# A change to a kernel

A Trainium2 kernel in raw Bass. Each change is traced through the code before it is run; then its result is given, and at the end why.

## The inputs

From the reference program:

~~~python
D_MODEL = 1024
BATCH = 1
SEQ = 256
DEPTH = 2
RMS_EPS = 1e-6
Q_BLOCK = 128
MLA_HEADS = 4
MLA_NOPE = 64
MLA_ROPE = 32
MLA_V = 64
MLA_Q_LORA = 256
MLA_KV_LORA = 128
MLA_WIDTH = MLA_HEADS * MLA_V
ROPE_THETA = 10000.0
GDN_HEADS = 4
GDN_DK = 128
GDN_DV = 128
GDN_CONV = 4
GDN_CHUNK = 64
GDN_WIDTH = GDN_HEADS * GDN_DV
MOBA_HEADS = 4
MOBA_DH = 64
MOBA_BLOCK = 256
MOBA_TOPK = 3
MOBA_WIDTH = MOBA_HEADS * MOBA_DH
T5_BUCKETS = 32
T5_MAX_DIST = 2048
MIX_WIDTH = MLA_WIDTH + GDN_WIDTH + MOBA_WIDTH
IN_SIZES = (
    MLA_Q_LORA, MLA_KV_LORA, MLA_ROPE, MLA_WIDTH,
    GDN_HEADS * GDN_DK, GDN_HEADS * GDN_DK, GDN_WIDTH, GDN_WIDTH,
    GDN_HEADS, GDN_HEADS,
    MOBA_WIDTH, MOBA_WIDTH, MOBA_WIDTH, MOBA_WIDTH,
)
IN_COLS = sum(IN_SIZES)
DEPTH_2 = 4
N_MIXERS = 3
PLE_DIM = 256
D_FF = 2816
EPS = 1e-6
HG_HEADS = 8
HG_DK = D_MODEL // HG_HEADS
HG_DV = D_MODEL // HG_HEADS
HG_CHUNK = 64
ML_HEADS = 4
ML_DQK = D_MODEL // 2 // ML_HEADS
ML_DV = D_MODEL // ML_HEADS
def setup_inputs(seed=0):
    out = dict(first_inputs(seed))
    for name, value in second_inputs(seed + 1).items():
        if name != "x":
            out[name + "_2"] = value
    return out
def setup_inputs(seed=0):
    import zlib
    import numpy as np
    out = dict(_drawn_inputs(seed))
    spreads = {}
    factors = {'norm_w': 3.719,
     'mla_q_norm': 8.0,
     'mla_kv_norm': 8.0,
     'gdn_norm_w': 6.54,
     'hg_lower_bounds_2': 2.766,
     'hg_g_norm_2': 4.325,
     'ml_norm_2': 7.71,
     'sw_q_norm_2': 8.0,
     'sw_k_norm_2': 8.0,
     'sw_sinks_2': 178.112}
    for name, (base, spread) in spreads.items():
        noise = np.random.default_rng([zlib.crc32(name.encode()), seed]).standard_normal(out[name].shape)
        drawn = base * np.exp(spread * noise) if base else spread * noise
        out[name] = __import__('jax').numpy.asarray(drawn.astype(out[name].dtype))
    for name, factor in factors.items():
        out[name] = (out[name] * factor).astype(out[name].dtype)
    return out
~~~

## The kernel

This version passes the check below. Parts that the changes do not touch are left out, as marked.

~~~python
import numpy as np
from contextlib import ExitStack
import concourse.bass as bass
from concourse import mybir
F32 = mybir.dt.float32
F32R = mybir.dt.float32r
ALU = mybir.AluOpType
ACT = mybir.ActivationFunctionType
AX = mybir.AxisListType
P = 128
S = 256
TT = S // P
D = 1024
KD = D // P
# ... lines 15 to 30 left out
    def up(self):
        self.n += 1
        return self.sem, 1
# ... lines 34 to 36 left out
    def made(self, back=0):
        return self.sem, max(self.n - back, 0)
    def at(self, value):
        return self.sem, value
class Kernel:
# ... lines 42 to 44 left out
        self.used = 0
# ... lines 46 to 65 left out
    def lo(self, dve, c, i=0):
# ... lines 67 to 72 left out
    def hi_for(self, act, c):
        self.hi(act, c + AHEAD)
# ... lines 75 to 115 left out
        self.at, self.parts = 0, {}
# ... lines 117 to 122 left out
class Norm:
    def __init__(self, k, gain, squares=KD):
        self.k, self.gain = k, gain
# ... lines 126 to 131 left out
        self.b, self.hi, self.lo, self.free = b, k.xh[b], k.xl[b], k.read_until[b]
# ... lines 133 to 144 left out
    def square(self, act, m, at):
        act.wait_ge(*at)
        act.activation(self.k.xn[:, m, :], self.k.x[:, m, :], ACT.Square).then_inc(self.k("square_made").sem, 1)
    def fold(self, dve):
        k, xn = self.k, self.k.xn
        dve.wait_ge(*k("square_made").at(self.squares))
        dve.tensor_tensor(xn[:, 0:4, :], xn[:, 0:4, :], xn[:, 4:8, :], ALU.add).then_inc(*k("square_step").up())
        dve.wait_ge(*k("square_step").made())
        dve.tensor_tensor(xn[:, 0:2, :], xn[:, 0:2, :], xn[:, 2:4, :], ALU.add).then_inc(*k("square_step").up())
        dve.wait_ge(*k("square_step").made())
        dve.tensor_tensor(xn[:, 0, :], xn[:, 0, :], xn[:, 1, :], ALU.add).then_inc(*k("squares_folded").up())
    def fold_step(self, dve, n):
        fold_six(self.k, dve, n, self.k.xn, self.k("square_made").at(self.squares - KD + (4, 6, 6)[n]), "squares_folded")
    def made(self):
        self.k.take(self.b, self.h0, self.l0, 1)
        self.k.summed = self.tiles, self.k("square_made").at(self.squares)
# ... lines 161 to 172 left out
def norm(k, gain, ahead=False):
    block = k.block
    t = Norm(k, gain, squares=2)
    adds, at, late = k.adds, k.x_at, k.late
    xn, x = k.xn, k.x
# ... lines 178 to 180 left out
    def _(act):
        for m in range(KD):
            t.split_hi(act, m, at[m])
        for j in range(2):
            act.activation(half(xn, j), half(x, j), ACT.Square).then_inc(squares.sem, 1)
# ... lines 186 to 201 left out
class Inner:
    def __init__(self, k, gain, outer):
        self.k, self.gain = k, gain
# ... lines 205 to 207 left out
        def _(dve):
            dve.tensor_tensor(k.both_gains[:, :], gain, outer, ALU.mult).then_inc(*k("both_gains_ready").up())
# ... lines 210 to 292 left out
def ffn(k):
    block = k.block
# ... lines 295 to 315 left out
    def _(pe):
# ... lines 317 to 326 left out
        def first():
# ... lines 328 to 331 left out
            def high(j):
# ... lines 333 to 429 left out
    k.inner = None
# ... lines 431 to 439 left out
    before = xr.made()
# ... lines 441 to 465 left out
def ple(k, layer, next_gain):
    block = k.block
    c0 = k.used
    xr, pl = k("x_ready"), k("p_lo_ready")
    gate, prod = k("ple_gate_ready"), k("ple_gated")
# ... lines 471 to 483 left out
    after = [xr.at(x0 + m + 1) for m in range(KD)]
    @block.tensor
    def _(pe):
# ... lines 487 to 511 left out
        for m in range(2, KD):
            k.wait_chunk(pe, gc(m))
            pe.wait_ge(*(gate.at(g0 + m - 2) if m > 2 else k("misc_free").made()))
# ... lines 515 to 524 left out
    def _(act):
# ... lines 526 to 529 left out
        for m in range(KD):
# ... lines 531 to 533 left out
            act.activation(k.s[:, m % 2, :], out(m), ACT.Sigmoid).then_inc(*gate.up())
# ... lines 535 to 544 left out
    def _(dve):
# ... lines 546 to 549 left out
        for m in range(KD):
# ... lines 551 to 556 left out
            dve.wait_ge(*gate.at(g0 + m + 1))
# ... lines 558 to 577 left out
    def _(act):
        act.wait_ge(*k("logits_ready").made())
        act.dma_start(k.p_all[:, :, :, :], io["p"]).then_inc(*k("p_loaded").up_dma())
# ... lines 581 to 594 left out
    k.xn = k.sb("xn", [P, KD, S])
# ... lines 596 to 604 left out
    k.inner = None
# ... lines 606 to 625 left out
    k.ps_acc = ctx.enter_context(nc.psum_tensor("ps_acc", [P, 4, 2 * S], F32))
# ... lines 627 to 632 left out
    k.block = ctx.enter_context(nc.Block())
    return k
def start(k, io):
    block = k.block
# ... lines 637 to 659 left out
    def _(act):
        act.dma_start(k.vec[:, :], io["vec"]).then_inc(*k("gains_loaded").up_dma())
        x_half(act, 0)
# ... lines 663 to 670 left out
def first_norm(k, gain):
    block = k.block
    t = Norm(k, gain, squares=2)
    at, squares = k.x_at, k("square_made")
    @block.scalar
    def _(act):
# ... lines 677 to 684 left out
        for j in range(2):
            half = slice(4 * j, 4 * j + 4)
            act.activation(k.xn[:, half, :], k.x[:, half, :], ACT.Square).then_inc(squares.sem, 1)
# ... lines 688 to 700 left out
    def _(pe):
        pe.wait_ge(*k("ones_ready").made())
        for _ in range(WARM):
            pe.matmul(k.ps_misc[:, 0:P], k.ones[:, :], k.ones[:, :], start=True, stop=True)
    t.made()
CONSTS = {}
# ... lines 707 to 711 left out
    at = sum(p.shape[1] for p in _parts)
# ... lines 713 to 751 left out
def con(k, name, a=0, b=None):
    lo, hi = CONSTS[name]
# ... lines 754 to 756 left out
def project(k, tiles, kt=KD, first=False, scaled=True, with_rstd=False, side=False, again=False, beside=None, before=None, banks=None, later=False, hi_done=False, within=None, alone=0):
    block, made, up = tools(k)
# ... lines 759 to 770 left out
    s0 = sc.n
    order = [t for t in range(len(tiles)) if scaled and tiles[t][0] != "mul"]
    def reads(engine, eng, split):
        for t, (who, rows, width, work) in enumerate(tiles):
# ... lines 775 to 791 left out
            if engine == "dve" and who == "mul":
# ... lines 793 to 798 left out
                ins.then_inc(*up("product_read_dve"))
# ... lines 800 to 803 left out
            if who == engine:
                if scaled:
                    eng.wait_ge(*sc.at(s0 + order.index(t) + 1))
# ... lines 807 to 818 left out
        def _(dve):
            reads("dve", dve, k.lo_for)
        @block.scalar
        def _(act):
            reads("act", act, k.hi_for)
    else:
        @block.scalar
        def _(act):
            reads("act", act, k.hi_for)
        @block.vector
        def _(dve):
            reads("dve", dve, k.lo_for)
# ... lines 831 to 908 left out
    k.used += n
    if banks:
        return [read[t] for t in range(n)]
    for t in range(n):
        if first and t in (2, 3):
            k.acc_by.append(read[t])
# ... lines 915 to 921 left out
def project_rows(k, dst, cols, wide):
    block, made, up = tools(k)
    c0, per, N = k.used, CH // cols, min(cols, 2 * S)
# ... lines 925 to 928 left out
    def _(act):
        for c in range(n):
            k.hi_for(act, c0 + c)
# ... lines 932 to 948 left out
    def _(dve):
# ... lines 950 to 955 left out
        ins.then_inc(*up("product_read_dve"))
    if not wide:
        k.gu_taken(b, made("product_read_dve"))
        k.slot = 1 - b
    k.used += n
class OutProjection:
    def __init__(self, k, next_gain, inner=None):
        self.k, self.next_gain, self.inner = k, next_gain, inner
        self.at, self.begun, self.banks, self.left, self.c0 = {}, set(), None, [], None
    def split(self, pair):
        self.split_hi(pair)
        self.split_lo(pair)
    def split_hi(self, pair):
        k = self.k
        if not self.at:
            self.b = b = 1 - k.cur
            self.hi, self.lo, self.free = k.xh[b], k.xl[b], k.read_until[b]
        hi, tiles = self.hi, slice(2 * pair, 2 * pair + 2)
        y_at, first = k.y_at[pair], not self.at
        @k.block.scalar
        def _(act):
            if first and self.free:
                act.wait_ge(*k.chunk_done.at(self.free))
            act.wait_ge(*y_at)
            act.activation(hi[:, tiles, :], k.xn[:, tiles, :], ACT.Copy).then_inc(*k("xn_hi_ready").up())
        self.at[pair] = k("xn_hi_ready").made(), None
    def split_lo(self, pair):
        k, hi, lo = self.k, self.hi, self.lo
        tiles, hi_at = slice(2 * pair, 2 * pair + 2), self.at[pair][0]
        @k.block.vector
        def _(dve):
            dve.wait_ge(*hi_at)
            dve.tensor_tensor(lo[:, tiles, :], k.xn[:, tiles, :], hi[:, tiles, :], ALU.subtract)\
               .then_inc(*k("xn_lo_ready").up())
        self.at[pair] = hi_at, k("xn_lo_ready").made()
    def place(self, banks, left=()):
        self.banks, self.left, self.c0 = list(banks), list(left), self.k.used
# ... lines 993 to 1002 left out
    def units(self, pe, n):
        k = self.k
        now, self.left = self.left[:n], self.left[n:]
        for t, j in now:
# ... lines 1007 to 1009 left out
            k.products(pe, self.bank(t), (self.c0 + t) % NS, j * P, P, self.hi[:, j, :], self.lo[:, j, :], first, False)
    def finish(self, pairs):
        k, c0 = self.k, self.c0
        assert not self.left and k.used == c0
        k.read_until[k.cur] = c0
        k.cur, k.xn_hi, k.xn_lo = self.b, self.hi, self.lo
        pr = k("product_read_dve")
        x0 = pr.n
        at = [pr.at(x0 + m + 1) for m in range(KD)]
        pr.n += KD
        nxt, inner = Norm(k, self.next_gain), self.inner
        hi, lo = self.hi, self.lo
        @k.block.tensor
        def _(pe):
            for pair in pairs:
                pe.wait_ge(*self.at[pair][0])
                for j in (2 * pair, 2 * pair + 1):
                    for t in range(4):
                        k.with_hi(pe, self.bank(t), (c0 + t) % NS, j * P, P, hi[:, j, :], self.begin(pe, t))
                pe.wait_ge(*self.at[pair][1])
                for t in range(4):
                    for j in (2 * pair, 2 * pair + 1):
                        done = pair == pairs[-1] and j % 2 == 1
                        mm = k.with_lo(pe, self.bank(t), (c0 + t) % NS, j * P, P, lo[:, j, :], done)
                        if done:
                            mm.then_inc(k.chunk_done.sem, 1)
            for t in range(4, KD):
                k.wait_chunk(pe, c0 + t)
                pe.wait_ge(*at[t - 4])
                for j in range(KD):
                    mm = k.products(pe, self.bank(t), (c0 + t) % NS, j * P, P, hi[:, j, :], lo[:, j, :], j == 0, j == KD - 1)
                mm.then_inc(k.chunk_done.sem, 1)
        def x_parts(act, m):
            nxt.split_hi(act, m, at[m])
            nxt.square(act, m, at[m])
            if inner:
                inner.square(act, m)
        @k.block.scalar
        def _(act):
            for t in range(KD):
                if t < KD - 2:
                    k.hi_for(act, c0 + t)
                if t:
                    x_parts(act, t - 1)
                if t == KD - 2:
                    k.hi_for(act, c0 + t)
            x_parts(act, KD - 1)
            k.hi_for(act, c0 + KD - 1)
        def fold(dve, n):
            nxt.fold_step(dve, n)
            if inner:
                inner.fold_step(dve, n)
        @k.block.vector
        def _(dve):
            k.lo_for(dve, c0)
            for t in range(KD):
                dve.wait_ge(*k.chunk_done.at(c0 + t + 1))
                dve.tensor_tensor(k.x[:, t, :], k.x[:, t, :], self.bank(t), ALU.add).then_inc(pr.sem, 1)
                if t:
# ... lines 1069 to 1075 stand in the diff
            nxt.split_lo(dve, KD - 1)
            fold(dve, 2)
            k.lo_for(dve, c0 + KD - 1)
        k.used += KD
        k.x_at = at
        nxt.made()
        k.inner = inner
        return at[4:]
class Attention:
    def __init__(self, k, n, q, kk, v, scale, bias, gate, y0, slopes=None, sink=None):
        self.k, self.q, self.kk, self.v, self.scale, self.bias = k, q, kk, v, scale, bias
        self.gate, self.y0, self.slopes, self.sink = gate, y0, slopes, sink
        A, H = k.arena, 4
# ... lines 1089 to 1095 left out
    def scores(self):
        block, made, up = tools(self.k)
        for tq in range(2):
            K = P * (tq + 1)
# ... lines 1100 to 1110 left out
    def weights(self):
        block, made, up = tools(self.k)
        for tq in range(2):
            K = P * (tq + 1)
# ... lines 1115 to 1117 left out
            def _(dve):
                dve.wait_ge(*self.scores_at[tq])
                dve.wait_ge(*made("transposed"))
                if self.slopes is None:
# ... lines 1122 to 1131 left out
                if self.sink is not None:
# ... lines 1133 to 1138 left out
            def _(act):
                act.wait_ge(*made("row_max_ready"))
                if self.sink is not None:
# ... lines 1142 to 1147 left out
    def values(self, fill=((), (), ())):
        k = self.k
        block, made, up = tools(k)
        H = 4
        pt0, pt1 = self.pt0, self.pt1
        for tq in range(2):
# ... lines 1154 to 1156 left out
            def _(dve):
                dve.wait_ge(*self.exp_at[tq])
                if self.sink is not None:
# ... lines 1160 to 1165 left out
            if fill[tq]:
                fill[tq]()
# ... lines 1168 to 1194 left out
        copier = block.scalar if self.gate is None else block.vector
        @copier
        def _(eng):
            eng.wait_ge(*made("transposed"))
            misc = k.ps_misc[:, :].rearrange("p (h t) -> p h t", h=H)
            if self.gate is None:
# ... lines 1201 to 1203 left out
        pt1_at = made("misc_free" if self.gate is not None else "pt1_ready")
        if fill[2]:
            fill[2]()
# ... lines 1207 to 1218 left out
        def _(eng):
            eng.wait_ge(*made("heads_ready"))
            heads = k.ps_sum[:, :].rearrange("p (m t) -> p m t", m=2)
            y = k.xn[:, self.y0:self.y0 + 2, :]
            if self.gate is None:
                eng.activation(y, heads, ACT.Copy).then_inc(*up("y_ready"))
            else:
                eng.wait_ge(*made("gate_ready"))
                eng.tensor_tensor(y, heads, self.gate, ALU.mult).then_inc(*up("y_ready"))
        k.y_at[self.y0 // 2] = made("y_ready")
def t5_bias(k, io):
    block, made, up = tools(k)
# ... lines 1231 to 1233 left out
    def _(pool):
        pool.wait_ge(*made("t5_one"))
        pool.wait_ge(*made("t5_table_loaded"))
        pool.wait_ge(*made("latent_spread"))
        pool.tensor_copy(rep.rearrange("p (h r) -> p h r", h=4), k.t5[0:33, :].unsqueeze(2).to_broadcast([33, 4, 32]))            .then_inc(*up("t5_rep"))
    @block.tensor
    def _(pe):
        pe.wait_ge(*made("t5_rep"))
        k.acc_free(pe)
        pe.matmul(k.ps_acc[:, 0, :], rep, con(k, "t5_hot")[0:33, :],
                  start=True, stop=True).then_inc(*up("t5_rows"))
    @block.vector
    def _(dve):
        dve.wait_ge(*made("t5_rows"))
        dve.tensor_copy(rows, k.ps_acc[:, 0, :]).then_inc(*up("acc_read"))
# ... lines 1249 to 1257 left out
def moba_keys(kz, m):
    def work(act, ps):
        act.activation(kz[0:64, 2 * m, :], ps[0:64, 0:S], ACT.Copy)
        return act.activation(kz[64:128, 2 * m + 1, :], ps[64:128, 0:S], ACT.Copy)
    return work
def first_layer(k, v, out, meanwhile=None, between=None):
    if meanwhile is not None:
        first_norm(k, v[:, 0:8])
    block, made, up = tools(k)
    H, TAPS, G = 4, 4, 8
    buf, ident = k.arena.buf, con(k, "ident")
    at = lambda a, n, w=S: buf[:, a:a + n * w].rearrange("p (m t) -> p m t", m=n)
# ... lines 1270 to 1272 left out
    mq, kz, mv, mgate = at(4240, 2), at(4752, 4), at(5776, 2), at(6288, 2)
    kh, qh, v_mla, gate = at(6800, 4), at(7824, 4), at(8848, 2), at(9360, 2)
    roots = k.latent_col[:, :]
    misc, cq, sq, t1 = buf[:, 9872:10128], at(10128, 3), at(10896, 3), at(11664, 4)
    rs, raw = buf[:, 12688:13200], at(14980, 2, S + 4)
    k.arena.clear()
    k.arena.parts.update(att_columns0=buf[:, 4192:4216], logit0_0=buf[:, 10128:10640], logit0_1=buf[:, 10640:11664],
                         pt0=buf[:, 11664:12688], pt1=buf[:, 12688:13200])
# ... lines 1281 to 1286 left out
    latent_gain, conv_w, gain, a_log, dt_bias = v[:, 8:11], v[:, 11:59], v[:, 59:60], v[:, 60:64], v[:, 64:68]
    cos, sin = con(k, "rope")[64:96, :], con(k, "rope")[96:128, :]
    tap, cd = k("first_tap_ready"), k("conv_ready")
    light = lambda dst: ("mul", False, P, dst)
# ... lines 1291 to 1310 left out
    def run(*named, later=False, hi_done=False, within=None):
        taps, plain = {}, []
        for i, (_, t) in enumerate(named):
            if isinstance(t, int):
                taps[i] = (t, convs[0] % 2, tap.n + 1)
                plain.append(light(raw[:, convs[0] % 2, 3:3 + S]))
                convs[0] += 1
                tap.n += 1
            else:
                plain.append(t)
        def before(dve, i):
            if i in taps and tap_end[taps[i][1]]:
                dve.wait_ge(*tap_end[taps[i][1]])
        def beside(eng, engine, i, read):
            if i not in taps:
                return
            t, b, n = taps[i]
# ... lines 1328 to 1339 left out
        c = k.used
        at = project(k, plain, beside=beside, before=before, banks=[bank(b) for b, _ in named], later=later,
                     hi_done=hi_done, within=within)
        for (b, _), w in zip(named, at):
            taken(b, w)
        if not later:
            return at
        def rest(dve, lo=True, taps=True):
            for i in range(len(plain)):
                if lo:
                    k.lo_for(dve, c + i)
                if taps:
# ... lines 1352 to 1356 left out
        def _(act):
            act.wait_ge(*last)
            act.activation(flat(qkv[:, first:end, :]), flat(qkv[:, first:end, :]), ACT.Silu).then_inc(*up("conv_silu_ready"))
    @block.gpsimd
    def _(pool):
        pool.wait_ge(*made("heads_ready"))
        pool.wait_ge(*made("y_ready"))
        pool.memset(raw[:, :, 0:3], 0.0)
        pool.memset(kz, 0.0).then_inc(*up("kz_zero"))
    project(k, [light(cq[:, m, :]) for m in range(3)], first=True, with_rstd=True,
            alone=4 if meanwhile is None else KD)
    c0 = k.used
# ... lines 1369 to 1378 left out
    k.used += 1
    @block.scalar
    def _(act):
        k.hi_for(act, c0)
        act.wait_ge(*made("product_read_dve"))
        act.activation(sq, cq, ACT.Square).then_inc(*up("square_ready"))
        act.preload_act_table_set("natural_log_exp_and_others")
    @block.vector
    def _(dve):
        k.lo_for(dve, c0)
        dve.wait_ge(*k.chunk_done.at(c0 + 1))
        dve.wait_ge(*made("kz_zero"))
        dve.tensor_tensor(misc, k.ps_acc[:, 0, 0:S], k.rstd[:, :], ALU.mult).then_inc(*up("acc_read"))
    run(("g0", 4))
# ... lines 1393 to 1420 left out
    def _(pool):
# ... lines 1422 to 1424 left out
        pool.tensor_copy(rs.rearrange("p (n c) -> p n c", n=4), roots.unsqueeze(2).to_broadcast([P, 4, P]))\
            .then_inc(*up("latent_spread"))
    run(("g1", light(gate[:, 0, :])))
# ... lines 1428 to 1454 left out
    left = [run(("g0", 5), later=True)]
    @block.vector
    def _(dve):
        dve.wait_ge(*k("latent_rows").at(k("latent_rows").n + 1))
        for m in range(3):
            ins = dve.scalar_tensor_tensor(out=sq[:, m, :], in0=cq[:, m, :], scalar=latent_gain[:, m:m + 1],
                                           in1=k.ps_sum[:, (m // 2) * S:(m // 2 + 1) * S], op0=ALU.mult, op1=ALU.mult)
        ins.then_inc(*up("latent_ready"))
        left[0](dve, taps=False)
    @block.tensor
    def _(pe):
        pe.wait_ge(*made("latent_spread"))
        for n in range(4):
            mm = pe.transpose(k.ps_sum[:, n * P:(n + 1) * P], rs[:, n * P:(n + 1) * P], ident)
        mm.then_inc(*up("latent_rows"))
    @block.scalar
# ... lines 1471 to 1486 stand in the diff
        dve.wait_ge(*gate_step.made())
        dve.scalar_tensor_tensor(out=view(g), in0=view(g), scalar=-1.0, in1=g8[:, 8, 0:4].unsqueeze(1).to_broadcast([P, 2, 4]),
# ... lines 1489 to 1496 stand in the diff
    psk = k.ps_acc[:, 2:4, :].rearrange("p j (h t) -> p (j h) t", h=2)
    ps_v, v_free = bank("s1")
    @block.tensor
    def _(pe):
        pe.wait_ge(*made("latent_lo_ready"))
        k.acc_free(pe)
        k.wait_chunk(pe, c1)
        for h in range(H):
            for j in range(2):
                mm = k.products(pe, psq[:, h, :], c1 % NS, j * 512 + h * P, P, k.lat_hi[:, j, :], k.lat_lo[:, j, :],
                                False, j == 1, start=(j == 0 and h % 2 == 0))
# ... lines 1508 to 1523 left out
    k.used += 2
    @block.scalar
    def _(act):
        k.hi_for(act, c1)
        act.wait_ge(*k.chunk_done.at(c1 + 1))
        act.activation(qh[0:64, :, :], psq[0:64, :, :], ACT.Copy)
        k.hi_for(act, c1 + 1)
# ... lines 1531 to 1546 left out
    def _(act):
        act.wait_ge(*made("kz_zero"))
    run(("g0", light(mq[:, 1, :])))
    left = [run(("g1", ("act", False, P, moba_keys(kz, 0))), later=True)]
    @block.tensor
    def _(pe):
        pe.wait_ge(*made("keys_ready"))
    att = Attention(k, 0, lambda h, tq: qh[0:96, h, tq * P:(tq + 1) * P], lambda h, K: kh[0:96, h, 0:K],
                    lambda kt, h: v_mla[:, kt, h * 64:(h + 1) * 64], 96.0 ** -0.5,
                    lambda tq: con(k, "causal", P if tq == 0 else 0).unsqueeze(1).to_broadcast([P, H, P * (tq + 1)]),
                    gate, 0)
    att.scores()
    att.weights()
    scored = made("scores_ready")
    def fill(*named, hi_done=False):
        for n in named:
            left.append(run(n, later=True, hi_done=hi_done))
    def rest(n):
        for _ in range(n):
            block.vector(left.pop(0))
    def silu_gate(dst, at):
        @block.scalar
        def _(act):
            act.wait_ge(*at)
            act.activation(dst, dst, ACT.Silu).then_inc(*up("gate_ready"))
# ... lines 1572 to 1579 stand in the diff
        for later in left:
            later(dve, taps=False)
        for later in left:
            later(dve, lo=False)
    left.clear()
    out.split_lo(0)
    keys_at = made("product_read_act")
    run(("s1", 1))
    conv_silu(4, 8)
    @block.scalar
    def _(act):
        act.wait_ge(*made("conv_silu_ready"))
        act.wait_ge(*scored)
        act.activation(sq_k, flat(qkv[:, 4:8, :]), ACT.Square).then_inc(*up("square_ready"))
# ... lines 1594 to 1596 left out
    values_at = made("product_read_dve")
    run(("s0", 2), ("g0", 3))
    run(("s1", light(z[:, 0, :])))
    conv_silu(0, 4)
    @block.scalar
    def _(act):
        act.wait_ge(*made("conv_silu_ready"))
        act.activation(sq_q, flat(qkv[:, 0:4, :]), ACT.Square).then_inc(*up("square_ready"))
        act.preload_act_table_set("natural_log_exp_and_others")
    squares_at.append(made("square_ready"))
    moba_gate_at = run(("s0", light(mgate[:, 1, :])))[0]
# ... lines 1608 to 1618 left out
    def _(pe):
        k.acc_free(pe)
        pe.wait_ge(*made("logits_ready"))
        sum_half(pe, 0)
    @block.scalar
    def _(act):
# ... lines 1625 to 1630 left out
        k.hi_for(act, k.used)
# ... lines 1632 to 1634 left out
    first_values = run(("g1", 8), later=True, hi_done=True, within=lambda pe: sum_half(pe, 1))
# ... lines 1636 to 1657 left out
    def _(dve):
        first_values(dve, taps=False)
# ... lines 1660 to 1667 left out
        first_values(dve, lo=False)
    @block.scalar
    def _(act):
        act.wait_ge(*made("beta_rows_ready"))
        act.activation(LT, brow, ACT.Copy)
        act.wait_ge(*made("decay_args"))
        act.activation(acc_flat, grow[:, 4 * P:8 * P], ACT.Exp).then_inc(*up("acc_read"))
    @block.vector
    def _(dve):
        rows = lambda m: flat(qkv[:, m:m + 4, :])
        dve.wait_ge(*k("rs_step").made(1))
        dve.tensor_tensor(rows(4), rows(4), rs_k, ALU.mult).then_inc(*up("k_ready"))
    root_q_at = made("rs_step")
    left = [run(("g0", light(z[:, 1, :])), later=True)]
# ... lines 1682 to 1689 left out
    def _(pe):
        pe.wait_ge(*keys_at)
        pe.wait_ge(*values_at)
    @block.vector
    def _(dve):
        dve.wait_ge(*made("t5_loaded"))
    att = Attention(k, 0, lambda h, tq: mq[:, h // 2, tq * P:(tq + 1) * P], lambda h, K: kz[:, h, 0:K],
                    lambda kt, h: mv[:, kt, h * 64:(h + 1) * 64], 64.0 ** -0.5,
                    lambda tq: k.t5b[:, tq, :, 0:P * (tq + 1)], mgate, 6)
    att.scores()
    att.weights()
# ... lines 1701 to 1706 left out
    def key_products():
        fill(("s0", light(z[:, 2, :])))
# ... lines 1709 to 1717 left out
        def _(dve):
            dve.wait_ge(*made("decay_exp"))
            dve.tensor_tensor(LT, LT, ET, ALU.mult).then_inc(*up("L_step"))
    def fill_second():
        silu_gate(mgate, moba_gate_at)
# ... lines 1723 to 1731 left out
        fill(("a2", light(z[:, 3, :])))
    def fill_third():
        @block.vector
        def _(dve):
            queries = flat(qkv[:, 0:4, :])
            dve.wait_ge(*root_q_at)
            dve.scalar_tensor_tensor(out=queries, in0=queries, scalar=128.0 ** -0.5, in1=rs_q,
                                     op0=ALU.mult, op1=ALU.mult).then_inc(*up("q_ready"))
        fill(("a3", 9))
        block.vector(lambda dve: left[0](dve, taps=False))
    att.values(fill=(key_products, fill_second, fill_third))
# ... lines 1743 to 1745 left out
    def _(act):
        act.wait_ge(*z_at)
        act.activation(flat(z), flat(z), ACT.Silu).then_inc(*up("gate_ready"))
# ... lines 1749 to 1789 left out
    def _(dve):
        left[3](dve, lo=False)
        mask_level(dve, 2)
# ... lines 1793 to 1837 left out
    for lv in range(1, LEVELS):
# ... lines 1839 to 1897 left out
        def _(dve):
# ... lines 1899 to 1909 left out
            if lv == 1:
                left[1](dve, taps=False)
                mask_decays(dve)
            if lv == 2:
                left[4](dve, lo=False)
                left[5](dve, lo=False)
# ... lines 1916 to 1918 left out
            if lv == 4:
                mask_level(dve, 6)
                left[2](dve, taps=False)
            if lv == 5:
                scale_queries(dve)
                left[3](dve, taps=False)
            if last:
                left[4](dve, taps=False)
                left[5](dve, taps=False)
# ... lines 1928 to 1934 left out
            def _(act):
                act.preload_act_table_set("natural_log_exp_and_others")
# ... lines 1937 to 1957 left out
    def _(act):
        for j in range(2):
            act.wait_ge(*k("U0_ready").made(1 - j))
            act.activation(U0[:, j * 4 * P:(j + 1) * 4 * P], gu[j], ACT.Copy).then_inc(*up("U0_copied"))
        k.gu_read, k.slot = [made("U0_copied")] * 2, 0
    @block.vector
    def _(dve):
        dve.wait_ge(*made("W_ready"))
        dve.tensor_copy(WT, acc01[:, 0, :]).then_inc(*up("W_copied"))
# ... lines 1967 to 1974 left out
    def _(act):
        act.wait_ge(*made("S_ready"))
        act.activation(ST, acc01[:, 1, :], ACT.Copy).then_inc(*up("S_copied"))
# ... lines 1978 to 1985 left out
    def _(dve):
        dve.wait_ge(*made("WS_ready"))
        dve.tensor_tensor(UN, U0[:, 4 * P:8 * P], acc01[:, 0, :], ALU.subtract).then_inc(*up("U_ready"))
    if between is not None:
        between()
    @block.tensor
    def _(pe):
        pe.wait_ge(*made("q_decayed"))
        for h in range(H):
            pair = acc23[:, h // 2, (h % 2) * S:(h % 2 + 1) * S]
            pe.matmul(pair[:, 0:P], four(U0)[:, h, :], four(AT)[:, h, :], start=(h % 2 == 0), stop=True, skip_group_check=True)
            pe.matmul(pair[:, P:S], h4(ST, h), h4(qg, h), start=False, stop=False, skip_group_check=True)
        pe.wait_ge(*made("U_ready"))
        for h in range(H):
            pair = acc23[:, h // 2, (h % 2) * S:(h % 2 + 1) * S]
            mm = pe.matmul(pair[:, P:S], h4(UN, h), four(AT)[:, 4 + h, :], start=False, stop=True, skip_group_check=True)
# ... lines 2002 to 2006 left out
    head_norm(k, [acc23[:, 0, :], acc23[:, 1, :]], [k("heads_ready").made(1 - j) for j in range(2)], [acc01[:, 0, :], acc01[:, 1, :]],
              bank_of(Y), bank_of(Lm[1]), gain, bank_of(z.rearrange("p m t -> p (m t)")), 2, P)
    @block.tensor
    def _(pe):
        out.units(pe, 5)
    @block.vector
    def _(dve):
        dve.wait_ge(*made("y_ready"))
        dve.tensor_copy(k.tiny[:, 0:1], k.xn[:, 2, 0:1]).then_inc(*up("acc_read"))
# ... lines 2016 to 2019 left out
def head_norm(k, outs, outs_at, sums, sq, rs, gain, gate, y0, width):
    block, made, _ = tools(k)
    sqs, sm, rd, rt, nm, y = (k(name) for name in ("square_ready", "sum_sq_ready", "head_sums_read", "rs_step",
                                                   "norm_step", "y_ready"))
    sq0, sm0, rd0, rt0, nm0 = sqs.n, sm.n, rd.n, rt.n, nm.n
    @block.scalar
    def _(act):
        for j in range(2):
            act.wait_ge(*outs_at[j])
            act.activation(sq(j), outs[j], ACT.Square).then_inc(*sqs.up())
    @block.tensor
    def _(pe):
        for j in range(2):
            pe.wait_ge(*sqs.at(sq0 + j + 1))
            for m in range(2):
                mm = pe.matmul(sums[j][:, m * S:(m + 1) * S], k.ones[:, :], sq(j)[:, m * S:(m + 1) * S],
                               start=(m == 0), stop=True, skip_group_check=True)
            mm.then_inc(*sm.up())
    @block.scalar
    def _(act):
        for j in range(2):
            act.wait_ge(*sm.at(sm0 + j + 1))
# ... lines 2042 to 2058 stand in the diff
    return w.reshape(K // P, P, N // P, P).transpose(2, 1, 0, 3).reshape(N // P, P, -1)
def as_rows(w):
    return w.reshape(-1, P, w.shape[1])
def as_wide(w):
    N = w.shape[1]
    per = CH // N
    return w.reshape(-1, per, P, N).transpose(0, 2, 1, 3).reshape(-1, P, CH)
def filled(chunks):
    n, p, c = chunks.shape
    return chunks if c == CH else np.concatenate([chunks, np.zeros((n, p, CH - c), chunks.dtype)], 2)
def first_chunks(w_in, w_uq, w_ukv, w_out):
    at = np.cumsum([0, 256, 128, 32, 256, 512, 512, 512, 512, 4, 4, 256, 256, 256, 256])
# ... lines 2071 to 2077 left out
    mg, (mq, mk, mgate), z = cols(3), (cols(n) for n in (10, 11, 13)), cols(7)
    conv, mv = as_columns(w_in[:, at[4]:at[7]]), as_wide(part(12))
    q, kk, v = (lambda n: conv[n:n + 1]), (lambda n: conv[4 + n:5 + n]), (lambda n: conv[8 + n:9 + n])
    return [cols(0), cols(1), as_columns(misc), kk(0), mg[0:1], kk(1), mg[1:2], kk(2), mq[0:1], uq,
            filled(w_ukv.reshape(1, P, 512)), mq[1:2], mk[0:1], mgate[0:1], q(0), mk[1:2], kk(3), q(1), mv, q(2), q(3),
            z[0:1], mgate[1:2], v(0), z[1:4], v(1), v(2), v(3), as_columns(w_out)]
# ... lines 2084 to 2092 left out
    block, made, up = tools(k)
# ... lines 2094 to 2097 left out
    def _(dve):
        dve.tensor_reduce(part(4), raw.rearrange("p (l m) -> p m l", l=4), AX.X, ALU.max).then_inc(*up("bounds_step"))
        dve.wait_ge(*made("bounds_step"))
        dve.tensor_tensor(e4.rearrange("p (l m) -> p l m", l=4), raw.rearrange("p (l m) -> p l m", l=4),
                          part(4).unsqueeze(1).to_broadcast([P, 4, KD]), ALU.subtract).then_inc(*up("bounds_step"))
    @block.scalar
    def _(act):
        act.wait_ge(*made("bounds_step"))
        act.activation(e4, e4, ACT.Exp).then_inc(*up("bounds_exp"))
# ... lines 2107 to 2118 left out
def load_masks(k, io):
    lo = CONSTS["levels"][0]
    @k.block.scalar
    def _(act):
        act.wait_ge(*k("y_ready").made())
        act.dma_start(k.const[:, lo:lo + CH], io["const"][:, N_CONST_1:N_CONST_1 + CH]).then_inc(*k("masks_loaded").up_dma())
class Levels:
    def __init__(self, k, g, plain, q, kk, f, f2, at0, at1, rotation):
# ... lines 2127 to 2131 left out
        self.totals, at = [part(f)], g * CH
        for lv in range(1, LEVELS):
            w = CH >> lv
            self.totals.append(f2[:, at:at + w])
# ... lines 2136 to 2150 left out
        up, made = self.k("q_decayed").up, self.k("q_decayed").made
        @self.k.block.vector
        def _(dve):
            dve.wait_ge(*forget_at)
            dve.tensor_tensor(self.q, self.plain, self.f, ALU.mult).then_inc(*up())
        self.q_at = made()
    def prepare(self, lv):
# ... lines 2158 to 2161 left out
        z = k.xn[:, :, :].rearrange("p m t -> p (m t)")[:, self.zn * CH:(self.zn + 1) * CH]
# ... lines 2163 to 2235 left out
        z, zn, at = self.operands[lv]
# ... lines 2237 to 2240 left out
        _, ps, at = self.product[lv]
# ... lines 2242 to 2255 left out
        _, ps, at = self.product["across"]
        @k.block.scalar
        def _(act):
            act.wait_ge(*at)
            act.activation(self.at0[:, self.heads, P:S], self.square(ps), ACT.Copy).then_inc(*k("across_copied").up())
# ... lines 2261 to 2275 left out
        _, ps, at = self.product["turned"]
# ... lines 2277 to 2280 left out
        def _(dve):
            dve.wait_ge(*at)
            dve.wait_ge(*self.copied)
            dve.copy_predicated(self.at1[:, self.heads, :], above, self.square(ps))
            dve.tensor_tensor(mine, mine, upper, ALU.mult).then_inc(*cp.up())
        self.copied = cp.made()
        self.read("turned", self.copied)
def hgrn(k, g_norm, lb, out):
    block, made, up = tools(k)
    A = k.arena
    H = 8
    q, kk, f, f2 = (A(n, H * S) for n in ("q", "k", "f", "f2"))
    v = A("v", 2 * H * P)
    gate = A("gate", H * S)
# ... lines 2295 to 2299 left out
    both = lambda ps: ps[:, 0:S].rearrange("p (t c) -> p t c", t=2)
# ... lines 2301 to 2310 left out
    def _(act):
        act.wait_ge(*made("y_ready"))
        act.wait_ge(*made("acc_read"))
# ... lines 2314 to 2321 left out
        def _(pool):
            for n in range(3):
                pool.wait_ge(*at[n])
                ins = factors(pool, 4 * g + n)
            ins.then_inc(*up("forget_ready"))
        @block.vector
        def _(dve):
            dve.wait_ge(*at[3])
            dve.wait_ge(*made("forget_ready"))
            factors(dve, 4 * g + 3).then_inc(*up("forgets_ready"))
# ... lines 2332 to 2334 left out
    def value_rows(c):
        half, j0 = c // 4, c % 4 * 2
        bank = lambda tt: k.ps_gu[tt][:, :] if half else k.ps_acc[:, 2 + tt, :]
# ... lines 2338 to 2351 left out
        def _(dve):
            k.lo_for(dve, c0)
            if c % 4 == 3:
# ... lines 2355 to 2358 left out
                ins.then_inc(*up("product_read_dve"))
# ... lines 2360 to 2368 left out
        def _(act):
            k.hi_for(act, c)
# ... lines 2371 to 2376 left out
    def _(pe):
        k.acc_free(pe)
# ... lines 2379 to 2428 left out
    def _(act):
        act.preload_act_table_set("natural_log_exp_and_others")
# ... lines 2431 to 2455 left out
    def _(act):
        for j in range(4):
            act.wait_ge(*heads_at[j])
            act.activation(bank_of(q, j), k.ps_acc[:, order[j], :], ACT.Square).then_inc(*up("square_ready"))
            square_at[j] = made("square_ready")
# ... lines 2461 to 2481 left out
        def _(dve):
            dve.wait_ge(*root_at[j])
            dve.tensor_tensor(bank_of(kk, j), bank_of(kk, j), k.ps_acc[:, order[j], :], ALU.mult).then_inc(*up("norm_step"))
        norm_at[j] = made("norm_step")
    def gated(j, gates_at):
        @block.vector
        def _(dve):
# ... lines 2489 to 2491 left out
            pair = k.xn[:, 2 * j:2 * j + 2, :].rearrange("p m t -> p (m t)")
# ... lines 2493 to 2497 left out
    def last_silu(j, at):
        @block.scalar
        def _(act):
            for w in at:
                act.wait_ge(*w)
            act.activation(bank_of(gate, j), bank_of(gate, j), ACT.Silu).then_inc(*up("gate_ready"))
# ... lines 2504 to 2520 left out
    def _(act):
        act.preload_act_table(ACT.Silu)
    gate_at = last_silu(2, [g4, g5])
# ... lines 2524 to 2529 left out
    gate_at = last_silu(3, [g6, g7])
# ... lines 2531 to 2535 left out
def end_mixer(k, out, banks):
    block, made, up = tools(k)
    out.place([(k.ps_gu[n], [k.gu_read[n]]) for n in range(2)] + banks)
    @block.vector
    def _(dve):
        dve.wait_ge(*made("y_ready"))
        dve.wait_ge(*made("end_of_mixer"))
        dve.tensor_copy(k.tiny[:, 15:16], k.xn[:, 7, 0:1]).then_inc(*up("end_of_mixer"))
        dve.wait_ge(*made("end_of_mixer"))
        dve.tensor_copy(k.tiny[:, 14:15], k.xn[:, 7, 0:1]).then_inc(*up("acc_read"))
# ... lines 2546 to 2548 left out
def mlstm(k, b_if, norm_g, out):
    block, made, up = tools(k)
    A = k.arena
    H, G = 4, 8
# ... lines 2553 to 2555 left out
    gate = A("gate", KD * S)
    squares = A("squares", KD * S)
    r, mrow, em, den = (A(n, H * S) for n in ("r", "mrow", "em", "den"))
    w0, s0 = A("w0", H * S), A("s0", H * S)
# ... lines 2560 to 2571 left out
    def _(act):
        act.wait_ge(*made("y_ready"))
        act.wait_ge(*made("acc_read"))
# ... lines 2575 to 2612 left out
    def _(dve):
        dve.wait_ge(*made("mlstm_gate_exp"))
        dve.tensor_tensor(nlf, low, neg, ALU.subtract).then_inc(*up("log_forget_ready"))
    project(k, [("mul", False, P, m(kt, h)) for h in range(2)])
    @block.tensor
    def _(pe):
        pe.wait_ge(*made("log_forget_ready"))
        pe.matmul(k.ps_misc[:, 0:8], upper, nlf, start=True, stop=True, skip_group_check=True)
        pe.matmul(k.ps_misc[:, 4:8], k.ones[:, :], nlf[:, 0:4], start=False, stop=True, skip_group_check=True)\
          .then_inc(*up("gate_columns_ready"))
    @block.vector
    def _(dve):
        dve.wait_ge(*made("gate_columns_ready"))
        dve.tensor_copy(fc, k.ps_misc[:, 0:8])
        dve.tensor_tensor(rc, k.ps_misc[:, 0:8], ig, ALU.add).then_inc(*up("misc_free"))
# ... lines 2628 to 2640 left out
    def _(act):
        act.wait_ge(*k("gate_rows_ready").made(1))
        act.activation(r, k.ps_acc[:, 0:2, :].rearrange("p j c -> p (j c)"), ACT.Copy).then_inc(*up("r_ready"))
# ... lines 2644 to 2673 left out
    def value_rows(c, then=None):
        half, j0 = c // 4, c % 4 * 2
        bank = lambda tt: k.ps_acc[:, 2 + tt, :] if half else (k.ps_sum, k.ps_misc)[tt][:, :]
        c0 = k.used
        @block.scalar
        def _(act):
            k.hi_for(act, c0)
# ... lines 2681 to 2694 left out
        def _(dve):
# ... lines 2696 to 2698 left out
            if c % 4 == 3:
# ... lines 2700 to 2702 left out
                ins.then_inc(*up("product_read_dve"))
# ... lines 2704 to 2771 left out
    def _(dve):
        dve.wait_ge(*made("den_abs"))
        dve.tensor_tensor(den, den, em, ALU.max).then_inc(*up("den_step"))
        dve.wait_ge(*made("den_step"))
        dve.scalar_tensor_tensor(out=den, in0=den, scalar=EPS, in1=den, op0=ALU.mult, op1=ALU.mult).then_inc(*up("den_step"))
# ... lines 2777 to 2792 left out
        def _(dve):
            dve.wait_ge(*sum_at_half[half])
            dve.wait_ge(*den_at)
            dve.scalar_tensor_tensor(out=d, in0=k.ps_gu[half][:, :], scalar=1.0 / 256, in1=d, op0=ALU.mult, op1=ALU.add)\
               .then_inc(*up("head_sums_read"))
        @block.scalar
        def _(act):
            act.wait_ge(*made("head_sums_read"))
            act.activation(d, d, ACT.Ln).then_inc(*up("rs_step"))
            act.wait_ge(*made("rs_step"))
            act.activation(d, d, ACT.Exp, scale=-0.5).then_inc(*up("rs_step"))
        return made("rs_step"), made("head_sums_read")
    norm_at = {}
    def normed(pair, root):
        @block.vector
        def _(dve):
            dve.wait_ge(*head_at[pair // 2])
# ... lines 2810 to 2815 left out
    def gated(pair, gate_at):
        @block.vector
        def _(dve):
            dve.wait_ge(*norm_at[pair])
            dve.wait_ge(*gate_at)
            y = k.xn[:, 2 * pair:2 * pair + 2, :].rearrange("p m t -> p (m t)")
            dve.tensor_tensor(y, y, bank_of(gate, pair), ALU.mult).then_inc(*up("y_ready"))
        k.y_at[pair] = made("y_ready")
    def last_sigmoid(pair, at):
        @block.scalar
        def _(act):
            for w in at:
                act.wait_ge(*w)
            act.activation(bank_of(gate, pair), bank_of(gate, pair), ACT.Sigmoid).then_inc(*up("gate_ready"))
# ... lines 2830 to 2844 left out
    def _(act):
        act.preload_act_table(ACT.Sigmoid)
    out.split_lo(0)
    g5 = gate_tile(5, k.ps_misc, misc_at)
    gate_at = last_sigmoid(2, [g4, g5])
# ... lines 2850 to 2861 left out
    gate_at = last_sigmoid(3, [g6, g7])
# ... lines 2863 to 2870 left out
class Window:
    def __init__(self, k, g, q, kz, v, slopes, sink):
        self.k, self.g, self.q, self.kz, self.v, self.slopes, self.sink = k, g, q, kz, v, slopes, sink
        A = k.arena
# ... lines 2875 to 2885 left out
    def scores(self, *waits):
        k = self.k
        @k.block.tensor
        def _(pe):
            for w in waits:
                pe.wait_ge(*w)
            for tq in range(2):
                K = P * (tq + 1)
# ... lines 2894 to 2933 left out
    def normal(self, tq):
        k, L = self.k, self.logit[tq]
        total, es = self.col(1, tq), self.col(2, tq)
        rs = k("row_sum_ready")
        @k.block.vector
        def _(dve):
            dve.wait_ge(*self.exp_at[tq])
            dve.tensor_tensor(total, total, es, ALU.add).then_inc(*rs.up())
            dve.wait_ge(*rs.made())
            dve.reciprocal(total, total).then_inc(*rs.up())
            dve.wait_ge(*rs.made())
# ... lines 2945 to 2970 left out
    def values(self, ps, free):
# ... lines 2972 to 2988 left out
        def _(act):
            act.wait_ge(*self.heads_at)
            act.activation(k.xn[:, 2 * self.g:2 * self.g + 2, :], self.heads_in.rearrange("p (m t) -> p m t", m=2),
                           ACT.Copy).then_inc(*k("y_ready").up())
        k.y_at[self.g] = self.y_at = k("y_ready").made()
def swa(k, gains, sinks, out):
    block, made, up = tools(k)
    A = k.arena
    q, sq, rs = (A(n, 10 * S).rearrange("p (m t) -> p m t", m=10) for n in ("q", "sq", "rs"))
    kz = A("kz", 4 * S).rearrange("p (h t) -> p h t", h=4)
# ... lines 2999 to 3001 left out
    def _(pool):
        pool.wait_ge(*made("y_ready"))
        pool.wait_ge(*made("acc_read"))
        pool.memset(small, 64 * EPS)
        pool.memset(kz, 0.0).then_inc(*up("kz_zero"))
    @block.scalar
    def _(act):
        act.wait_ge(*made("y_ready"))
        act.wait_ge(*made("acc_read"))
        act.preload_act_table_set("natural_log_exp_and_others")
# ... lines 3012 to 3016 left out
        def _(act):
            act.wait_ge(*read[m])
            act.wait_ge(*read[m + 1])
            act.activation(sq[:, m:m + 2, :], q[:, m:m + 2, :], ACT.Square).then_inc(*up("square_ready"))
# ... lines 3021 to 3032 left out
    def logs(m):
        ps, at = sum_at[m]
        scale, bias = (1.0, small) if m == 8 else (1.0 / 64, k.eps[:, 0:1])
        @block.scalar
        def _(act):
            if m == 8:
                act.wait_ge(*made("kz_zero"))
            act.wait_ge(*at)
            act.activation(flat(rs, m), ps, ACT.Ln, scale=scale, bias=bias).then_inc(*up("rs_step"))
        root_at[m] = made("rs_step")
    def roots(m):
        @block.scalar
        def _(act):
            act.wait_ge(*root_at[m])
            act.activation(flat(rs, m), flat(rs, m), ACT.Exp, scale=-0.5).then_inc(*up("rs_step"))
        root_at[m] = made("rs_step")
    def scaled(m):
        @block.vector
        def _(dve):
            dve.wait_ge(*root_at[m])
            dve.scalar_tensor_tensor(out=q[:, m:m + 2, :], in0=q[:, m:m + 2, :], scalar=gains[:, 0:1],
                                     in1=rs[:, m:m + 2, :], op0=ALU.mult, op1=ALU.mult).then_inc(*up("att_operands"))
# ... lines 3055 to 3111 left out
    def values(g):
        n, ps, free = next_bank()
        w[g].values(ps, free)
        k.gu_taken(n, ("values", g))
# ... lines 3116 to 3214 left out
    at = out.finish((3,))
# ... lines 3216 to 3224 left out
def ple_chunks(w_gate, w_proj):
    gate = as_columns(w_gate)
# ... lines 3227 to 3242 left out
    def _(sp):
        for m in range(KD):
            sp.wait_ge(*k.x_at[m])
            sp.dma_start(out[:, m, :], k.x[:, m, :]).then_inc(*k("stored").up_dma())
        sp.wait_ge(*k("stored").made())
VEC_FIRST, VEC_SECOND = 68, 4 * KD
N_VEC = 2 * VEC_FIRST + KD + 4 * VEC_SECOND + 4 * KD + 2 + (8 + KD) + (2 + 16)
def build(nc, io, out, n_chunks):
    with ExitStack() as ctx:
# ... lines 3252 to 3254 left out
        at = [0]
# ... lines 3256 to 3261 left out
        gain = lambda layer, n: gains[layer][:, n * KD:(n + 1) * KD]
        bounds, hg_norm, ml, sw = vec(4 * KD), vec(2), vec(8 + KD), vec(18)
        first_layer(k, firsts[0], OutProjection(k, firsts[1][:, 0:8]), lambda: t5_bias(k, io), lambda: lower_bounds(k, bounds))
        inner = Inner(k, final, gain(0, 0))
# ... lines 3266 to 3335 left out
~~~

## The check

Each version is built for the chip and then run in the instruction-level simulator with its race detector on. The run must end, and the outputs must be finite and agree with the reference within bounds. A version can fail by a data race, a semaphore race, a deadlock, NaN or inf, wrong values, a read of memory that it has not written, or a refusal by the build. The simulator fills memory that was never written with NaN and refuses most reads of bytes that still belong to an earlier tile.

## Change 1, to the kernel above

~~~diff
--- before.py
+++ after.py
@@ -1069,7 +1069,7 @@
                     nxt.split_lo(dve, t - 1)
                 if 0 < t < KD - 2:
                     k.lo_for(dve, c0 + t)
-                if t == 5:
+                if t == (KD - 1 if inner else 5):
                     fold(dve, 0)
             k.lo_for(dve, c0 + KD - 2)
             fold(dve, 1)
@@ -1471,16 +1471,21 @@
     def _(act):
         act.wait_ge(*made("latent_ready"))
         act.activation(k.lat_hi[:, :, :], sq, ACT.Copy).then_inc(*up("latent_hi_ready"))
+    left.append(run(("g1", light(gate[:, 1, :])), later=True))
+    gate_at = made("product_read_dve")
     @block.vector
     def _(dve):
         dve.wait_ge(*made("latent_hi_ready"))
         dve.tensor_tensor(k.lat_lo[:, :, :], sq, k.lat_hi[:, :, :], ALU.subtract).then_inc(*up("latent_lo_ready"))
-    left.append(run(("g1", light(gate[:, 1, :])), later=True))
-    gate_at = made("product_read_dve")
     @block.vector
     def _(dve):
         left[0](dve, lo=False)
-        left[1](dve)
+        left[1](dve, taps=False)
+    if meanwhile is not None:
+        meanwhile()
+    @block.vector
+    def _(dve):
+        left[1](dve, lo=False)
         dve.wait_ge(*made("gate_exp"))
         dve.scalar_tensor_tensor(out=g, in0=aa, scalar=0.0, in1=low, op0=ALU.max, op1=ALU.add).then_inc(*gate_step.up())
         dve.tensor_scalar(beta, beta, 1.0, None, ALU.add).then_inc(*gate_step.up())
@@ -1489,8 +1494,6 @@
                                  op0=ALU.mult, op1=ALU.mult)
         dve.reciprocal(beta, beta).then_inc(*gate_step.up())
     gates_at = gate_step.made()
-    if meanwhile is not None:
-        meanwhile()
     run(("g0", 6), ("g1", light(mq[:, 0, :])))
     c1 = k.used
     psq = k.ps_acc[:, 0:2, :].rearrange("p j (h t) -> p (j h) t", h=2)
@@ -1572,8 +1575,13 @@
     def fill_second():
         rest(2)
         silu_gate(gate, gate_at)
-        fill(("a1", ("act", False, P, moba_keys(kz, 1))))
-    att.values(fill=(lambda: fill(("s0", light(mgate[:, 0, :])), ("a0", 0)), fill_second, lambda: fill(("a2", 7))))
+        high.append(k.used)
+        fill(("a1", ("act", False, P, moba_keys(kz, 1))), hi_done=True)
+    def fill_third():
+        block.scalar(lambda act: k.hi_for(act, high[0]))
+        fill(("a2", 7))
+    high = []
+    att.values(fill=(lambda: fill(("s0", light(mgate[:, 0, :])), ("a0", 0)), fill_second, fill_third))
     out.split_hi(0)
     @block.vector
     def _(dve):
@@ -2042,17 +2050,19 @@
             act.activation(rs(j), sums[j], ACT.Ln, scale=1.0 / width, bias=k.eps[:, 0:1]).then_inc(*rd.up())
             act.wait_ge(*rd.at(rd0 + j + 1))
             act.activation(rs(j), rs(j), ACT.Exp, scale=-0.5).then_inc(*rt.up())
+    pair = lambda j: k.xn[:, y0 + 2 * j:y0 + 2 * j + 2, :].rearrange("p m t -> p (m t)")
     @block.vector
     def _(dve):
+        dve.wait_ge(*made("gate_ready"))
         for j in range(2):
+            dve.wait_ge(*outs_at[j])
+            dve.wait_ge(*sqs.at(sq0 + j + 1))
+            dve.scalar_tensor_tensor(out=pair(j), in0=outs[j], scalar=gain, in1=gate(j), op0=ALU.mult, op1=ALU.mult)\
+               .then_inc(*nm.up())
+        for j in range(2):
+            dve.wait_ge(*nm.at(nm0 + j + 1))
             dve.wait_ge(*rt.at(rt0 + j + 1))
-            dve.tensor_tensor(rs(j), rs(j), outs[j], ALU.mult).then_inc(*nm.up())
-            dve.wait_ge(*nm.at(nm0 + j + 1))
-            if j == 0:
-                dve.wait_ge(*made("gate_ready"))
-            pair = k.xn[:, y0 + 2 * j:y0 + 2 * j + 2, :].rearrange("p m t -> p (m t)")
-            dve.scalar_tensor_tensor(out=pair, in0=rs(j), scalar=gain, in1=gate(j), op0=ALU.mult, op1=ALU.mult)\
-               .then_inc(*y.up())
+            dve.tensor_tensor(pair(j), pair(j), rs(j), ALU.mult).then_inc(*y.up())
             k.y_at[y0 // 2 + j] = y.made()
 def as_columns(w):
     K, N = w.shape
~~~

### Trace

1. The diff, hunk by hunk.
- Hunk 1 (`OutProjection.finish`, DVE): `fold(dve, 0)` moves from t == 5 to t == 7 when `inner` is set. Touches `k.xn`, `square_made`.
- Hunk 2 (`first_layer`): `run(("g1", light(gate[:, 1, :])), later=True)` is traced before the `lat_lo` subtract. `left[1]` splits into `taps=False` and `lo=False`, with `meanwhile()` between them. Touches bank g1, `product_read_dve`, `latent_hi_ready`, `rep`, `rows`, `ps_acc[:, 0, :]`, `acc_read`.
- Hunk 3: removes the old `meanwhile()` call after `gates_at`.
- Hunk 4: the a1 run gets `hi_done=True`, and its `k.hi_for(act, high[0])` is issued at the head of `fill_third`. New list `high`.
- Hunk 5 (`head_norm`): `pair(j)` in `k.xn` first gets `outs * gain * gate`, then is multiplied by `rs(j)`. Touches `norm_step`, `rs_step`, `square_ready`, `gate_ready`, `y_ready`, acc23 banks.

2. Hunk 1, loop by hand with `inner`. At t = 5 there is no fold now. At t = 7 DVE runs the add for tile 7, `split_lo(6)`, `fold(0)`, `k.lo_for(c0 + 6)`, `fold(1)`, `split_lo(7)`, `fold(2)`, `k.lo_for(c0 + 7)`. Can `lo_for(c0 + 6)` after the wait on `chunk_done.at(c0 + 8)` form a cycle? That order is unchanged, and `hi_for` shows the split runs `AHEAD` chunks forward. `fold_step(0)` waits `square_made.at(squares - 8 + 4)`, met after ACT's `x_parts(3)`, which needs only `at[3]` from DVE trip 3. A later fold keeps all its waits. The relative order of the three folds stays 0, 1, 2. Without `inner` nothing moves. `fold_six` is left out.

3. Hunk 2, the moved run. `run` touches `k.used`, `tap.n` and the bank record; the subtract block bumps only `latent_lo_ready`. `gate_at = made("product_read_dve")` is still taken directly after the run, so its value is the same. The subtract still has `dve.wait_ge(*made("latent_hi_ready"))`, and `run` shows no `up` of that semaphore. DVE order becomes: read of g1, subtract, `left[0](lo=False)`. Does the g1 read wait on something behind the subtract? PE's order is unchanged: transposes, g1 chunk, and only later `pe.wait_ge(*made("latent_lo_ready"))`. The g1 chunk's lo part was issued `AHEAD` chunks earlier. ACT's order is `lat_hi` copy, then `hi_for`, as before. No cycle forms.

4. Hunk 2, `left[1](dve, lo=False)`. The tile is `light(...)`, not an int, so `taps` is empty and `beside` returns at `if i not in taps`. The second call issues nothing by the printed lines. `left[1](dve, taps=False)` issues the same `lo_for` as before.

5. Hunks 2 and 3, `meanwhile()` = `t5_bias`. Nothing for PE, ACT or Pool is traced between the new and old call sites; only the DVE gate block lies there. So one thing moves: `dve.tensor_copy(rows, k.ps_acc[:, 0, :])` now runs ahead of the gate steps. It keeps `dve.wait_ge(*made("t5_rows"))`. The matmul waits on `t5_rep` and `k.acc_free(pe)`; Pool waits on `t5_one`, `t5_table_loaded`, `latent_spread`. None of these printed waits names `gate_step`. The gate block bumps only `gate_step`, so each `made(...)` value in `t5_bias` is as before. Could `rows` overlap `g`, `aa`, `low` or `beta`, so that the earlier copy overwrites them? The definitions of `rows`, `rep` and those gate names are left out. The later `psq` matmuls into `ps_acc[:, 0:2]` still call `k.acc_free(pe)` after the `acc_read` increment.

6. Hunk 4, names. `high = []` is bound before `att.values` calls `fill_second`, and `high.append(k.used)` precedes `fill`, so `high[0]` is the a1 chunk, call it c. `fill_third` runs later, at `fill[2]()`, and finds it.

7. Hunk 4, order on ACT. Before: `hi_for(c)` inside a1's reads, so `hi(c + AHEAD)`. Now it comes after the remaining tq = 1 work of ACT and just ahead of `hi_for(c + 1)` from `fill(("a2", 7))`. Chunk order c, c + 1 is kept, so a count by chunk number still climbs in sequence. Who needs `hi(c + AHEAD)`? First, DVE's `lo_for(c)`, deferred by `later=True` to `later(dve, taps=False)` after `att.values`; `rest(2)` pops only two older entries. Second, PE's products of chunk c + AHEAD, traced at a2 or later, hence after `fill_third`'s ACT block even for AHEAD = 1. Does `hi_for(c)` wait on something behind it? It can need only a free slot and a load for an earlier-released chunk, and it now sits later, when more chunks are done. With `gate` set, `copier` is `block.vector`, so the neighbouring copy is not on ACT. The bodies of `hi`, `lo`, `wait_chunk` and the handling of `hi_done` are left out.

8. Hunk 5, PSUM banks. `outs[j]` is `acc23[:, j, :]`, one 512-column bank each. ACT reads it with `Square`; DVE now reads it earlier. The Trainium skill, PSUM — Partial Sum Buffer, states that two engines reading one bank and quadrant together collide. `dve.wait_ge(*sqs.at(sq0 + j + 1))` puts the DVE read of bank j after ACT's. ACT's `Ln` reads `sums[j]` in acc01, other banks. PE's writes into the bank are covered by `outs_at[j]`. The instruction has one PSUM tensor input, `in0`; `in1=gate(j)` is SBUF and `gain` a pointer scalar, which is legal.

9. Hunk 5, counts. `nm` gets two increments, `nm0 + 1` and `nm0 + 2`, and `y` two, as before. The Trainium skill, VectorE: DVE Perf Modes, warns that a same-engine read after write needs a semaphore; `dve.wait_ge(*nm.at(nm0 + j + 1))` supplies it. `rs(j)` is read after `rt.at(rt0 + j + 1)`. ACT increments `rt` twice, after Exp 0 and Exp 1. `gate_ready` is now waited first; the Silu of `z` was traced long before and needs nothing from this block. Value: outs × gain × gate × rs, the same product in another order. `y_ready` for j = 1 follows waits on both `nm` values, so later writers of acc23 remain covered by the `tiny` copy's `acc_read`.

10. Hunk 5, earlier write of `k.xn[:, 2:6]`. The write lost its wait on `rt`, which implied PE's sum matmuls and ACT's `Ln`. Who last touched tiles 2 to 5? The norm squares and folds at the layer's start, consumed before the first projection's results. `split_hi(0)` reads tiles 0:2 and MoBA writes 6:8, both disjoint. The `Levels` use of `xn` belongs to `hgrn`. If `Y`, the squares buffer, lay in `xn[:, 2:6]`, the write would race with PE's read of `sq(j)`, since `sqs` does not cover that read. The definition of `Y` is left out; no printed line places it in `xn`.

11. Weighing. No printed line yields a fault. The riskiest new access is the DVE read of `outs[j]` beside ACT's `Square`, closed by `dve.wait_ge(*sqs.at(sq0 + j + 1))`. The residual risks are a race through the unseen placement of `Y` or `rows`, then a cycle through the unseen `hi_done` path. The version is expected to pass.

Verdict before the run: it passes the check (chance of passing: 77 in 100).

### Result

The version passed the check. It also gave the right result on a Trainium2 chip.

## Why change 1 passed

A near version failed with a data race:

~~~text
PsumBankConflict: PSUM bank conflict (core 0): Activation READ(ps_acc) and the earlier DVE READ(ps_acc) both use PSUM bank 4, partitions 0-31, and nothing orders them: the earlier instruction is DVE instruction #215 and engine Activation is only synchronized with DVE instructions through #208.
[cut]
~~~

From that version to this one:

~~~diff
--- before.py
+++ after.py
@@ -2057,4 +2057,5 @@
         for j in range(2):
             dve.wait_ge(*outs_at[j])
+            dve.wait_ge(*sqs.at(sq0 + j + 1))
             dve.scalar_tensor_tensor(out=pair(j), in0=outs[j], scalar=gain, in1=gate(j), op0=ALU.mult, op1=ALU.mult)\
                .then_inc(*nm.up())
~~~

The change was most exposed in `head_norm`. The old DVE block read `outs[j]` only after `dve.wait_ge(*rt.at(rt0 + j + 1))`, and `rt` follows ACT's `Square` of `outs[j]` through `sqs`, `sm` and `rd`. That chain protected the bank in the old kernel. The new `scalar_tensor_tensor` reads `outs[j]` before any wait on `rt`, and both ACT and DVE are released by the same `outs_at[j]`.

The deciding rule comes from the Trainium skill, PSUM — Partial Sum Buffer: two engines on one bank and quadrant at once collide, reads against reads included, and colliding readers mostly get wrong data. The line `dve.wait_ge(*sqs.at(sq0 + j + 1))` keeps it: `sqs` is raised by the `Square` itself, so DVE reads bank j only after ACT has finished with it.

The near version lacks only that line. Its message reports an Activation READ and an earlier DVE READ of `ps_acc` in bank 4, partitions 0-31, with ACT synchronized through DVE #208 and the read at #215. The message does not name the instructions; they are likely the `Square` and the new `scalar_tensor_tensor`. Message and page agree. The near version on a chip: not run.

The trace in hindsight. Step 8 decided it: it cited the read-against-read rule and closed it with `dve.wait_ge(*sqs.at(sq0 + j + 1))`, the one line the near version lacks. Step 2 rested on the left-out `fold_six`, steps 3 and 7 on `hi`, `lo`, `wait_chunk`, `AHEAD` and the `hi_done` path, step 5 on where `rows` lies, and steps 8 and 10 on the definitions of `acc23` and `Y`. The pass settles the residual doubts for this check: no race through `Y` or `rows` was reported, and the delayed `hi_for` formed no cycle. The chip run also gave the right result.

To carry over. When a reordering moves an engine's read of a PSUM bank ahead of a wait it used to follow, list which other engine's accesses to that bank the wait covered, reads included, and check that something which still orders the read against them, such as a wait on that reader's own completion semaphore, replaces it.
